# A change to a kernel

A Trainium2 kernel in Tile. Each change is traced through the code before it is run; then its result is given, and at the end why.

## The inputs

From the reference program:

~~~python
D_MODEL = 1024
BATCH = 1
SEQ = 128
DEPTH = 2
DEC_BATCH = 1
DEC_SEQ = 256
PAST_LEN = 128
GRID_W = 64
N_HEADS = 8
KV_HEADS = 2
HEAD_DIM = 64
Q_PER_KV = N_HEADS // KV_HEADS
ATTN_W = N_HEADS * HEAD_DIM
KV_W = KV_HEADS * HEAD_DIM
CONV_W = D_MODEL // 4
HYENA_W = D_MODEL // 4
MIX_W = ATTN_W + CONV_W + HYENA_W
IN_W = ATTN_W + 2 * KV_W + 2 * CONV_W + 3 * HYENA_W
WINDOW = 128
BLOCK = 128
CONV_K = 31
SHORT_K = 3
HYENA_ORDER = 2
HYENA_EMB = 33
HYENA_BANDS = (HYENA_EMB - 1) // 2
HYENA_HID = 64
D_FF = 2816
N_MOD = 9
ROPE_BASE = 10000.0
EPS = 1e-6
NEG_INF = -1e30
kernel_name = 'hybrid_prefix_diffusion_step'
F32 = jnp.float32
~~~

The reference program's inputs, by name, type and shape:

~~~text
x_prompt: float32 [1, 128, 1024]
x_sample: float32 [1, 256, 1024]
c: float32 [1, 1024]
cache_k: float32 [1, 2, 128, 2, 64]
cache_v: float32 [1, 2, 128, 2, 64]
c_ctx: float32 [1024]
w_mod: float32 [2, 1024, 9216]
b_mod: float32 [2, 9216]
g_ffn1: float32 [2, 1024]
g_mix: float32 [2, 1024]
g_ffn2: float32 [2, 1024]
g_final: float32 [1024]
w1_gate: float32 [2, 1024, 2816]
w1_up: float32 [2, 1024, 2816]
w1_down: float32 [2, 2816, 1024]
w2_gate: float32 [2, 1024, 2816]
w2_up: float32 [2, 1024, 2816]
w2_down: float32 [2, 2816, 1024]
w_in: float32 [2, 1024, 2048]
w_out: float32 [2, 1024, 1024]
attn_sink: float32 [2, 8]
conv_dw: float32 [2, 31, 256]
conv_dw_b: float32 [2, 256]
conv_ln_g: float32 [2, 256]
conv_ln_b: float32 [2, 256]
conv_pw: float32 [2, 256, 256]
hy_short_w: float32 [2, 3, 768]
hy_short_b: float32 [2, 768]
hy_w1: float32 [2, 33, 64]
hy_b1: float32 [2, 64]
hy_f1: float32 [2, 64]
hy_w2: float32 [2, 64, 64]
hy_b2: float32 [2, 64]
hy_f2: float32 [2, 64]
hy_w3: float32 [2, 64, 1024]
hy_log_decay: float32 [2, 1024]
hy_bias: float32 [2, 2, 256]
~~~

## The kernel

This version passes the check below. Parts that the changes do not touch are left out, as marked.

~~~python
import math
from contextlib import ExitStack
import numpy as np
import concourse.bacc as bacc
import concourse.bass as bass
import concourse.tile as tile
from concourse import mybir
from concourse.bass_utils import run_bass_kernel_spmd
F32 = mybir.dt.float32
F32R = mybir.dt.float32r
AF = mybir.ActivationFunctionType
ALU = mybir.AluOpType
AX = mybir.AxisListType
D, DEPTH, NP, NS, PAST = 1024, 2, 128, 256, 128
T = NP + NS
TB = T + 2
KT = D // 128
FF, NFF = 2816, 22
CK = 31
EPS = 1e-6
TWO_PI_HI = 6.28125
TWO_PI_LO = 2.0 * math.pi - TWO_PI_HI
MAGIC = 12582912.0
SEGS = ((0, NP, 0), (NP, T, 1))
CHUNK = 8
NCHUNK = DEPTH * (2 * 3 * NFF * KT + 16 * KT + 8 * KT + 4) // CHUNK
MODS = {(0, 0): (33, 15), (0, 2): (30, 5), (1, 0): (32, 5), (1, 2): (8, 0)}
HB = NP + NS + 2
HSEG = ((0, NP, 0, NP), (NP + 2, NS, NP, NS))
TIMES = (np.arange(NP), np.arange(0, NS, 2), np.arange(1, NS, 2))
TLEN = (NP, NS, NS)
W_IN_TILES = ["v0", "v1", "x10", "x11", "x20", "x21", "a0", "g0", "a1", "g1", "k", "v", "q0", "q1", "q2", "q3"]
SLOTS = {"h": 12, "hy": 4, "cv": 3, "ut": 1, "H": 1, "sw": 1, "q": 2, "kv": 2, "P": 6, "pt": 3}
HID = ["pt"] * 3 + ["kv"] * 2 + ["ut"] + ["q"] * 2 + ["P"] * 6 + ["hy"] * 3 + ["cv"] + ["H"] * 2 + ["sw"] * 2
START_TILES = ["a0", "x11", "g0", "v0"]
PROGRAM = ("v1 x10 a1 H g1 H H q1 k q0 C q3 v C q2 A C H x21 A V H C A x20 V C V H A C V C A V W W W V W V "
           "W W W W W W W W W W W W").split()
STARTUP = ("z c F F M4 D1 e M0 D2 w X0 M1 F M7 G M2 F X1 X2 M5 G M3 F X3 F F X4 F G M6 G X5 F G G F X6 X7 f G R F F S "
           "G F").split()
SPIN = (12, 3, 6)
LATE = {5: "cond", 12: "cst"}
MOD0 = {(0, 0): 5, (0, 2): 5, (1, 0): 5, (1, 2): 4}
RSTD = (3, 6)
W_ORDER = [6, 7, 4, 5, 0, 1, 3, 2]
DVE_NORM = [[], [4, 3, 2, 1, 7], [5, 7, 1, 2, 4]]
RAWJ = 4
BOOST = 94
SPLIT = 4
MBOOST = 100
PAIR = 400
RAW = 5
LAST_X = 8
NT = 6
def w_in_perm():
    cols = []
    base = {"k": 512, "v": 640, "a0": 768, "a1": 896, "g0": 1024, "g1": 1152, "v0": 1280, "v1": 1408,
            "x10": 1536, "x11": 1664, "x20": 1792, "x21": 1920}
    for n in W_IN_TILES:
        if n[0] == "q":
            j = int(n[1])
            cols += list(range(64 * j, 64 * j + 64)) + list(range(256 + 64 * j, 256 + 64 * j + 64))
        else:
            cols += list(range(base[n], base[n] + 128))
    return np.array(cols)
def w_out_perm():
    rows = []
    for j in range(4):
        rows += list(range(64 * j, 64 * j + 64)) + list(range(256 + 64 * j, 256 + 64 * j + 64))
    return np.array(rows + list(range(512, 1024)))
VEC = {}
def _vec_layout():
    off = 0
    def put(name, n):
        nonlocal off
        VEC[name] = off
        off += n
    for l in range(DEPTH):
        put(("bmod", l), 144)
        for g in ("g1", "gm", "g2"):
            put((g, l), 16)
        put(("dwb", l), 2)
        put(("lng", l), 2)
# ... lines 83 to 90 left out
NVEC = _vec_layout()
def fm(a):
    a = np.asarray(a)
    return a.reshape(-1, 128).T
def pack_vec(i):
    v = np.zeros((128, NVEC), np.float32)
    def put(name, a):
        v[:, VEC[name]:VEC[name] + a.shape[1]] = a
    for l in range(DEPTH):
        put(("bmod", l), np.repeat(fm(i["b_mod"][l]), 2, axis=1))
        for g, n in (("g1", "g_ffn1"), ("gm", "g_mix"), ("g2", "g_ffn2")):
            put((g, l), np.repeat(fm(i[n][l]), 2, axis=1))
        put(("dwb", l), fm(i["conv_dw_b"][l]))
        put(("lng", l), fm(i["conv_ln_g"][l]))
# ... lines 105 to 108 left out
        put(("sink", l), np.broadcast_to(i["attn_sink"][l].reshape(2, 4).T.reshape(1, 8), (128, 8)))
    put("mlp", np.stack([i[n].reshape(128) for n in ("hy_b1", "hy_f1", "hy_b2", "hy_f2")], axis=1))
    put("cond", np.stack([fm(i["c_ctx"]), fm(i["c"][0])], axis=2).reshape(128, 16))
    return v
CST = {}
def make_cst():
    parts, off = [], 0
    def put(name, a):
        nonlocal off
        a = np.asarray(a, np.float32)
        if a.shape[0] < 128:
            a = np.concatenate([a, np.zeros((128 - a.shape[0], a.shape[1]), np.float32)])
        CST[name] = off
        parts.append(a)
        off += a.shape[1]
    put("ident", np.eye(128))
    p = np.arange(128)
    tn = [(TIMES[i].astype(np.float32) / np.float32(TLEN[i] - 1)).astype(np.float32)[:, None] for i in range(3)]
    put("ntn", -np.concatenate(tn, axis=1))
    m0 = (p > 0).astype(np.float32)[:, None]
    put("m0", np.concatenate([m0, -m0], axis=1))
    inverse = []
    for i in range(3):
        th = np.pi * (2 * p[None, :] + 1) * TIMES[i][:, None] / (2.0 * TLEN[i])
        put(("fw", i), np.concatenate([np.cos(th), np.sin(th)], axis=1))
        inverse.append(np.concatenate([np.cos(th).T, np.sin(th).T], axis=1) / TLEN[i])
    early = off
    for i in range(3):
# ... lines 137 to 145 left out
    z = np.zeros((128, 128))
    put("mask", np.concatenate([np.where(q[None, :] >= q[:, None], 0.0, -1e30), z, z,
                                np.where(q[None, :] <= q[:, None], 0.0, -1e30), z], axis=1))
    main = off
    zs = []
    for i in range(3):
        L = np.float32(TLEN[i])
        t = TIMES[i].astype(np.float32)
        bands = np.linspace(1e-4, 15, 16, dtype=np.float32)
        a = (np.float32(2.0 * math.pi) * t[:, None] * bands[None, :] / L).astype(np.float32).astype(np.float64)
        zs.append(np.concatenate([(t / (L - 1))[:, None], np.cos(a), -np.sin(a)], axis=1))
    put("zT", np.concatenate(zs, axis=0).T)
    return np.ascontiguousarray(np.concatenate(parts, axis=1)), main, early
CST_ARR, NCST, EARLY = make_cst()
class Kernel:
    def __init__(self, ctx, tc, d):
        self.tc, self.nc, self.d = tc, tc.nc, d
        self.plan = []
        pool = lambda **k: ctx.enter_context(tc.tile_pool(**k))
        self.cp = pool(name="cp", bufs=1)
        self.sp = pool(name="sp", bufs=1)
        self.pp = pool(name="pp", bufs=1, space=bass.MemoryType.PSUM)
        self.dp = pool(name="dp", bufs=1, space=bass.MemoryType.DRAM)
        self.uid = 0
        self.cur = None
    def name(self, s):
        self.uid += 1
        return f"{s}_{self.uid}"
    def S(self, tag, shape, dt=F32):
        return self.sp.tile(list(shape), dt, tag=tag, name=self.name(tag), bufs=SLOTS[tag])
    def t(self, w=T):
        return self.sp.tile([128, w], F32, tag="t", name=self.name("t"), bufs=NT)
    def small(self, w, tag="small", bufs=10):
        return self.sp.tile([128, w], F32, tag=tag, name=self.name(tag), bufs=bufs)
    def psum(self, tag):
        return self.pp.tile([128, 512], F32, tag=tag, name=self.name(tag), bufs=2)
    def vec(self, name, i=0, n=1):
        o = VEC[name] + i
        return self.vecs[:, o:o + n]
    def cst(self, name, i=0, n=128):
        o = CST[name] + i
        return self.csts[:, o:o + n]
    def after(self, inst, other):
        if other is not None:
            self.tc.add_manual_dep(inst.ins, other.ins.name,
                                   mybir.DependencyInfo(mybir.DependencyClass.Sync, mybir.DependencyReason.DATA),
                                   reason="pairs of row or column tiles issue together")
    def raw(self, src):
        r = self.sp.tile([128, CHUNK * 128], F32, tag="raw", name=self.name("raw"), bufs=RAW)
        self.nc.sync.dma_start(out=r, in_=src)
        return r
    def blk(self, desc):
        nc = self.nc
        if self.cur is None:
            with self.tc.high_priority(offset=self.boost):
                raw = self.raw(self.d["stream"][len(self.plan)])
                hi = self.sp.tile([128, CHUNK * 128], F32R, tag="hi", name=self.name("hi"), bufs=SPLIT)
                lo = self.sp.tile([128, CHUNK * 128], F32R, tag="lo", name=self.name("lo"), bufs=SPLIT)
# ... lines 204 to 207 left out
        hi, lo = self.last_chunk = self.cur
        i = len(self.plan[-1])
        self.plan[-1].append(desc)
        if i == CHUNK - 1:
            self.cur = None
        s = slice(i * 128, i * 128 + 128)
        return hi[:, s], lo[:, s]
    def mm3(self, out, w, x, start, stop):
        nc = self.nc
        nc.tensor.matmul(out, lhsT=w[0], rhs=x[0], start=start, stop=False)
        nc.tensor.matmul(out, lhsT=w[0], rhs=x[1], start=False, stop=False)
        nc.tensor.matmul(out, lhsT=w[1], rhs=x[0], start=False, stop=stop)
    def gemm(self, cols, xs, tags, hooks={}):
        accs = [self.psum(t) for t in tags]
        for k in range(len(xs) if not hooks else KT):
            if k in hooks:
                hooks[k]()
            self.accumulate(accs, cols, k, xs[k], k == 0, k == (KT if hooks else len(xs)) - 1)
        return accs
    def accumulate(self, accs, cols, k, x, start, stop):
        for a, (w, l, j) in zip(accs, cols):
            self.mm3(a[:, :x[0].shape[1]], self.blk((w, l, k, j)), x, start, stop)
    def split(self, src, hl):
        nc = self.nc
        nc.scalar.copy(out=hl[:, 0, :], in_=src)
        nc.vector.tensor_tensor(out=hl[:, 1, :], in0=src, in1=hl[:, 0, :].bitcast(F32), op=ALU.subtract)
        return hl[:, 0, :], hl[:, 1, :]
    def mod_start(self, kb):
        nc = self.nc
        ps = self.psum("at")[:, 0:256]
        for half in range(2):
            raw = self.raw(self.d["wms"][kb, half])
            for j in range(4):
                nc.tensor.matmul(ps[32 * j:32 * j + 32, :], lhsT=self.scond[:, half * 4 + j, :],
                                 rhs=raw[:, j * 256:(j + 1) * 256], start=half == 0, stop=half == 1,
                                 tile_position=(0, 32 * j))
        row = self.t(256)
        nc.scalar.copy(out=row, in_=ps)
        tp = self.psum("at")[:, 0:256]
        for b in range(2):
            nc.tensor.transpose(tp[:, b * 128:(b + 1) * 128], row[:, b * 128:(b + 1) * 128], self.ident)
        v = tp.rearrange("p (b j i) -> p b i j", b=2, j=4, i=32)[:, :, 0:2, :]
        for kind in range(2):
            m = self.mods[0, 0, kind][:, 2 * kb:2 * kb + 2]
            nc.vector.tensor_reduce(out=m, in_=v[:, 1 - kind], axis=AX.X, op=ALU.add)
            self.mod_finish(0, 0, kind, 2 * kb, 2)
    def mod_finish(self, l, sub, kind, o, n):
        nc = self.nc
        m = self.mods[l, sub, kind][:, o:o + n]
        nc.vector.tensor_tensor(out=m, in0=m, in1=self.vec(("bmod", l), 16 * (3 * sub + kind) + o, n), op=ALU.add)
        if kind == 1:
            g = self.vec((("g1", "gm", "g2")[sub], l), o, n)
            nc.vector.scalar_tensor_tensor(out=m, in0=m, scalar=1.0, in1=g, op0=ALU.add, op1=ALU.mult)
        if kind == 2 and sub != 1:
            nc.vector.tensor_scalar(out=m, in0=m, scalar1=0.5, scalar2=None, op0=ALU.mult)
    def mod_unit(self, l, sub, kind, k):
        nc = self.nc
        assert "cond" in self.loaded
        with self.tc.high_priority(offset=MBOOST):
            raw = self.raw(self.d["wmod"][l, 8 * (3 * sub + kind) + k])
        m = self.mods[l, sub, kind]
        for ci in range(2):
            nc.vector.scalar_tensor_tensor(out=self.junk, in0=raw, scalar=1.0, in1=self.cb[:, ci, :], op0=ALU.mult,
                                           op1=ALU.mult, accum_out=m[:, 2 * k + ci:2 * k + ci + 1])
        if k == KT - 1:
            self.mod_finish(l, sub, kind, 0, 16)
    def emit_mod(self, n):
        for _ in range(n):
            if self.modq:
                self.mod_unit(*self.modq.pop(0))
    def need_mod(self, l, sub, kind):
        assert (l, sub, kind, KT - 1) not in self.modq
    def square(self, kt):
        nc = self.nc
        if kt == 0:
            self.sqs = self.sp.tile([128, T], F32, tag="sqs", name=self.name("sqs"), bufs=1)
            nc.scalar.activation(out=self.sqs, in_=self.x[kt], func=AF.Square)
        else:
            s = self.t()
            nc.scalar.activation(out=s, in_=self.x[kt], func=AF.Square)
            nc.vector.tensor_tensor(out=self.sqs, in0=self.sqs, in1=s, op=ALU.add)
    def late_rstd(self):
        box = []
        def bcast():
            self.rb = self.rstd_bcast(box[0])
        return {RSTD[0]: lambda: box.append(self.rstd_diag(self.sqs, D)), RSTD[1]: bcast}
    def rstd_cols(self, sqs, n, tag="sp"):
        nc = self.nc
        st = self.psum(tag)
        for i in range(3):
            for j, q in enumerate(sqs):
                nc.tensor.matmul(st[:, i:i + 1], lhsT=q[:, i * 128:(i + 1) * 128], rhs=self.ones[:, 0:1],
                                 start=j == 0, stop=j == len(sqs) - 1)
        v = self.small(3, "rs", 4)
        nc.vector.tensor_scalar(out=v, in0=st[:, 0:3], scalar1=1.0 / n, scalar2=EPS, op0=ALU.mult, op1=ALU.add)
        r = self.small(3, "rs", 4)
        nc.gpsimd.tensor_tensor(out=r, in0=v, in1=self.mhalf[:, 0:3], op=ALU.pow)
        return r
    def rstd_diag(self, sqs, n):
        nc = self.nc
        r = self.rstd_cols([sqs], n)
        dg = self.t()
        for i in range(3):
            nc.vector.tensor_scalar(out=dg[:, i * 128:(i + 1) * 128], in0=self.ident, scalar1=r[:, i:i + 1],
                                    scalar2=None, op0=ALU.mult)
        return dg
    def rstd_bcast(self, dg):
        nc = self.nc
        ps = self.psum("sp")
        nc.tensor.matmul(ps[:, :T], lhsT=self.ones, rhs=dg, start=True, stop=True)
        rb = self.sp.tile([128, T], F32, tag="rb", name=self.name("rb"), bufs=2)
        nc.scalar.copy(out=rb, in_=ps[:, :T])
        return rb
    def hidden(self, l, sub, k):
        nc = self.nc
        A, B = self.mods[l, sub, 1], self.mods[l, sub, 0]
# ... lines 324 to 333 left out
    def normalize(self, l, sub, k):
        nc = self.nc
        A, B = self.mods[l, sub, 1], self.mods[l, sub, 0]
        t = self.t()
        nc.vector.tensor_tensor(out=t, in0=self.x[k], in1=self.rb, op=ALU.mult)
        for a, b, ci in SEGS:
            i = 2 * k + ci
            nc.scalar.activation(out=t[:, a:b], in_=t[:, a:b], func=AF.Identity, scale=A[:, i:i + 1], bias=B[:, i:i + 1])
        return self.split(t, self.S("h", (128, 2, T), F32R))
    def scaled(self, ps, out=None):
        if out is None:
            out = self.t()
        self.nc.vector.tensor_tensor(out=out, in0=ps[:, :T], in1=self.rb, op=ALU.mult)
        return out
    def shift(self, ps, mul=None):
        b = self.small(2)
        if mul is None:
            self.nc.vector.tensor_copy(out=b, in_=ps[:, T:TB])
        else:
            self.nc.vector.tensor_scalar(out=b, in0=ps[:, T:TB], scalar1=mul, scalar2=None, op0=ALU.mult)
        return b
    def normed(self, ps, outs):
        t, b = self.scaled(ps), self.shift(ps)
        for (s, e, ci), o in zip(SEGS, outs):
            self.nc.scalar.activation(out=o, in_=t[:, s:e], func=AF.Identity, bias=b[:, ci:ci + 1])
    def residual(self, ps, l, sub, d):
        nc = self.nc
        G = self.mods[l, sub, 2]
        for a, b, ci in SEGS:
            k = 2 * d + ci
            nc.vector.scalar_tensor_tensor(out=self.x[d][:, a:b], in0=ps[:, a:b], scalar=G[:, k:k + 1],
                                           in1=self.x[d][:, a:b], op0=ALU.mult, op1=ALU.add)
        nl, ns = (l, sub + 1) if sub < 2 else (l + 1, 0)
        self.hs.append(self.hidden(nl, ns, d))
        self.square(d)
    def token_major(self, d):
        nc = self.nc
        tp = self.psum("at")
        for b in range(3):
            nc.tensor.transpose(tp[:, b * 128:(b + 1) * 128], self.x[d][:, b * 128:(b + 1) * 128], self.ident)
        nc.scalar.copy(out=self.x[d], in_=tp[:, :T])
    def blk4(self, descs):
        w = [self.blk(i) for i in descs]
        n = (len(self.plan[-1]) - 4) * 128
        hi, lo = self.last_chunk
        return hi[:, n:n + 512], lo[:, n:n + 512]
# ... lines 380 to 421 left out
    def ffn(self, l, which):
# ... lines 423 to 426 left out
        hid = []
        def split(h):
            tag = HID[len(hid)]
            if tag not in ("H", "sw"):
                hl = self.S(tag, (128, 2, T), F32R)
            elif tag != HID[len(hid) - 1]:
                self.pair = self.S(tag, (128, 2, 2, T), F32R)
                hl = self.pair[:, 0]
            else:
                hl = self.pair[:, 1]
            hid.append(self.split(h, hl))
        def act_raw(gp, up):
            s, gb = self.scaled(gp), self.shift(gp)
            h, ub = self.scaled(up), self.shift(up)
            for a, b, ci in SEGS:
                nc.scalar.activation(out=s[:, a:b], in_=s[:, a:b], func=AF.Silu, bias=gb[:, ci:ci + 1])
                nc.vector.scalar_tensor_tensor(out=h[:, a:b], in0=h[:, a:b], scalar=ub[:, ci:ci + 1], in1=s[:, a:b],
                                               op0=ALU.add, op1=ALU.mult)
            split(h)
        def act(gp, up):
            s = self.t()
            nc.scalar.activation(out=s, in_=gp[:, :T], func=AF.Silu)
            nc.vector.tensor_tensor(out=s, in0=up[:, :T], in1=s, op=ALU.mult)
            split(s)
        first = [(m, l, j) for j in range(2) for m in (g, u)]
# ... lines 452 to 490 left out
    def mix(self, l):
# ... lines 492 to 494 left out
        st = {"q": [None] * 4, "nq": 0, "cat": cat}
# ... lines 496 to 501 left out
        for n in PROGRAM:
            if n == "M":
                self.emit_mod(1)
            elif n in chains:
                next(chains[n], None)
            else:
                self.evacuate(l, n, self.gemm([col(n)], hs, ["acc"])[0], st)
        for c in chains.values():
            assert next(c, None) is None
    def evacuate(self, l, n, ps, st):
        if n[0] in "vx" and n != "v":
            key, c = n[:-1], int(n[-1])
            if key not in st:
                st[key] = self.S("hy", (128, 2, HB))
            self.short_conv(l, {"v": 0, "x1": 2, "x2": 4}[key] + c, ps, st[key][:, c, :])
        elif n[0] == "a":
            st[n] = a = self.scaled(ps)
            ab = self.shift(ps, 0.5)
            for s, e, ci in SEGS:
                self.nc.scalar.activation(out=a[:, s:e], in_=a[:, s:e], func=AF.Identity, scale=0.5,
                                          bias=ab[:, ci:ci + 1])
        elif n[0] == "g":
            if "u" not in st:
# ... lines 525 to 528 left out
        elif n == "v":
            self.attn_v(l, ps, st)
        else:
            j = int(n[1])
            if st["nq"] % 2 == 0:
# ... lines 534 to 536 left out
            self.normed(ps, [q[:, s:e] for s, e, _ in SEGS])
            self.rope(q[:, NP:T], [(slice(0, 128), q[:, NP:T])])
    def project(self, l, st):
        for g in range(2):
            accs = [self.psum(t) for t in ("acc", "S", "acc", "S")]
            cols = [("w_out", l, 4 * g + d) for d in range(4)]
            for i, k in enumerate(W_ORDER):
                self.accumulate(accs, cols, k, st["cat"][k], i == 0, i == KT - 1)
                if i < KT - 1:
                    yield
            for d, a in enumerate(accs):
                self.residual(a, l, 1, 4 * g + d)
            if g == 0:
                yield
    def halves(self, ps):
        return ps[:, NP:T].rearrange("p (e m) -> p m e", e=2)
    def parts(self, w):
        return w.rearrange("p (i c) -> p i c", i=2)
    def pairs(self, y):
        return y.rearrange("p (m e) -> p m e", e=2)
    def short_conv(self, l, i, ps, y):
        nc = self.nc
        u = self.t(HB + 2)
        nc.gpsimd.memset(u[:, 0:1], 0.0)
        nc.gpsimd.memset(u[:, NP + 1:NP + 3], 0.0)
        nc.gpsimd.memset(u[:, HB + 1:HB + 2], 0.0)
        self.normed(ps, [u[:, o + 1:o + 1 + w] for o, w, _, _ in HSEG])
        w = lambda k: self.vec(("hsw", l), 3 * i + k)
        nc.scalar.activation(out=y, in_=u[:, 0:HB], func=AF.Identity, scale=w(0), bias=self.vec(("hsb", l), i))
        for k in (1, 2):
            nc.vector.scalar_tensor_tensor(out=y, in0=u[:, k:k + HB], scalar=w(k), in1=y, op0=ALU.mult, op1=ALU.add)
    def conv_in(self, a, pg, y):
        nc = self.nc
        th, gb = self.scaled(pg), self.shift(pg, 0.5)
        for s, e, ci in SEGS:
            nc.scalar.activation(out=th[:, s:e], in_=th[:, s:e], func=AF.Tanh, scale=0.5, bias=gb[:, ci:ci + 1])
        nc.vector.scalar_tensor_tensor(out=y, in0=th, scalar=1.0, in1=a, op0=ALU.add, op1=ALU.mult)
    def dft(self, src, t):
        U = self.psum("sp")
        for ri in range(2):
            k = src[ri].shape[0]
            self.nc.tensor.matmul(U[:, ri * 256:ri * 256 + 256], lhsT=self.cst(("fw", t), 128 * ri, 128)[:k],
                                  rhs=src[ri], start=True, stop=True)
        return U
    def butterfly(self, odd, even, dif, tot):
        nc = self.nc
        nc.scalar.copy(out=dif, in_=odd)
        nc.vector.tensor_tensor(out=tot, in0=even, in1=dif, op=ALU.add)
        nc.vector.tensor_tensor(out=dif, in0=even, in1=dif, op=ALU.subtract)
    def spectral(self, l, o, u, off, box):
        nc = self.nc
        ut = self.S("ut", (128, 3, 256))
        H = self.S("H", (128, 3, 512))
        nc.sync.dma_start(out=H, in_=self.Hd[l, o])
        cols = (slice(0, NP), slice(off, off + NS, 2), slice(off + 1, off + NS, 2))
        for lo, n in ((1, 2), (0, 1)):
            tp = self.psum("sp")
            for i in range(n):
                for c in range(2):
                    k = i * 256 + c * 128
                    nc.tensor.transpose(tp[:, k:k + 128], u[:, c, cols[lo + i]], self.ident)
            nc.scalar.copy(out=ut[:, lo:lo + n, :], in_=tp[:, :n * 256].rearrange("p (n c) -> p n c", c=256))
        yield
# ... lines 600 to 602 left out
        U = self.dft(x(2), 2), self.dft(x(1), 1)
# ... lines 604 to 606 left out
        for f, W, p in ((1, tot, tot), (2, dif, dif), (0, U0, p0)):
# ... lines 608 to 615 left out
        Y = p0, q, dif
        for c in range(2):
            ps = self.psum("sp")
            for t in range(3):
                for ri in range(2):
                    k = ri * 256 + c * 128
                    nc.tensor.matmul(ps[:, t * 128:(t + 1) * 128], lhsT=Y[t][:, k:k + 128],
                                     rhs=self.cst(("iv", t), 128 * ri, 128), start=ri == 0, stop=ri == 1)
            box.append(ps)
    def hyena(self, l, st):
# ... lines 626 to 651 left out
    def conformer(self, l, st):
# ... lines 653 to 656 left out
        for c, ps in enumerate(box):
            b = self.vec(("dwb", l), c)
            nc.scalar.activation(out=y[:, c, 0:NP], in_=ps[:, 0:NP], func=AF.Identity, bias=b)
            nc.scalar.activation(out=self.pairs(y[:, c, NP:T]), in_=self.halves(ps), func=AF.Identity, bias=b)
        yield
        mu = self.psum("sp")
        for c in range(2):
            nc.tensor.matmul(mu[:, :T], lhsT=self.ones, rhs=y[:, c, :], start=c == 0, stop=c == 1)
        s = self.S("cv", (128, 2, T))
        for c in range(2):
            nc.vector.scalar_tensor_tensor(out=y[:, c, :], in0=mu[:, :T], scalar=-1.0 / 256, in1=y[:, c, :],
                                           op0=ALU.mult, op1=ALU.add)
            nc.scalar.activation(out=s[:, c, :], in_=y[:, c, :], func=AF.Square)
        nc.vector.tensor_tensor(out=s[:, 0, :], in0=s[:, 0, :], in1=s[:, 1, :], op=ALU.add)
        yield
# ... lines 672 to 676 left out
        for c in range(2):
            z, h = y[:, c, :], th[:, c, :]
            nc.vector.tensor_tensor(out=z, in0=z, in1=rb, op=ALU.mult)
            nc.scalar.activation(out=z, in_=z, func=AF.Identity, scale=self.vec(("lng", l), c),
                                 bias=self.vec(("lnb", l), c))
            nc.scalar.activation(out=h, in_=z, func=AF.Tanh, scale=0.5)
            nc.vector.scalar_tensor_tensor(out=h, in0=h, scalar=1.0, in1=z, op0=ALU.add, op1=ALU.mult)
            hl = self.S("cv", (128, 2, T), F32R)
            nc.scalar.mul(out=hl[:, 0, :], in_=h, mul=0.5)
            nc.vector.scalar_tensor_tensor(out=hl[:, 1, :], in0=h, scalar=0.5, in1=hl[:, 0, :].bitcast(F32),
                                           op0=ALU.mult, op1=ALU.subtract)
            zs.append((hl[:, 0, :], hl[:, 1, :]))
        yield
        for o, a in enumerate(self.gemm([("conv_pw", l, o) for o in range(2)], zs, ["sp", "sp"])):
            st["cat"][4 + o] = self.split(a[:, :T], self.S("cv", (128, 2, T), F32R))
    def rope(self, src, outs):
        nc = self.nc
        a, b = self.t(NS), self.t(NS)
        nc.vector.stream_shuffle(out=b, in_=src, mask=[(i + 16) % 32 for i in range(32)])
        nc.vector.tensor_tensor(out=b, in0=b, in1=self.cst("sin", 0, NS), op=ALU.mult)
        nc.vector.tensor_tensor(out=a, in0=src, in1=self.cst("cos", 0, NS), op=ALU.mult)
        for p, o in outs:
            nc.vector.tensor_tensor(out=o, in0=a[p], in1=b[p], op=ALU.add)
    def attn_k(self, l, ps, st):
        nc = self.nc
        kr = self.S("pt", (128, T))
        self.normed(ps, [kr[:, s:e] for s, e, _ in SEGS])
        nc.gpsimd.dma_start(out=self.d["nk"][l], in_=kr[:, 0:NP])
        ks = self.S("kv", (128, NS + PAST))
        st["kv"] = self.S("kv", (128, 768))
        kp = st["kv"][:, 0:NP]
        nc.scalar.copy(out=kp, in_=kr[:, 0:NP])
        nc.gpsimd.dma_start(out=ks[:, NS:NS + PAST], in_=self.d["ck"][l])
        self.rope(kr[:, NP:T], [(slice(0, 128), ks[:, 0:NS])])
        st["k"] = kp, ks
    def attn_v(self, l, ps, st):
        nc = self.nc
        vr = self.S("pt", (128, T))
        self.normed(ps, [vr[:, s:e] for s, e, _ in SEGS])
        nc.gpsimd.dma_start(out=self.d["nv"][l], in_=vr[:, 0:NP])
        tp = self.psum("at")
        for i in range(3):
            nc.tensor.transpose(tp[:, i * 128:(i + 1) * 128], vr[:, i * 128:(i + 1) * 128], self.ident)
        st["vt"] = vt = st["kv"][:, 256:768].rearrange("p (n c) -> p n c", c=128)
        nc.scalar.copy(out=vt[:, 0:3, :], in_=tp[:, 0:T].rearrange("p (n c) -> p n c", c=128))
        nc.gpsimd.dma_start(out=vt[:, 3, :], in_=self.d["cv"][l])
    def scores(self, l, st):
        nc = self.nc
        kk, st["sums"], st["probs"] = st["k"], {}, {}
        read = None
        for b in range(3):
            for js in ((0, 1, 2, 3),) if b == 0 else ((0, 1), (2, 3)):
                if b:
                    yield
                if js[0] == 0:
                    sm = self.small(40, "st", 3)
                if b == 0:
                    banks = [self.psum("S") for _ in range(2)]
                    S = {(j, g): banks[g][:, j * 128:(j + 1) * 128] for j in js for g in range(2)}
                else:
                    S = {(j, g): self.psum("at" if j % 2 else "S")[:, :384] for j in js for g in range(2)}
                kz = kk[min(b, 1)]
                for j in js:
                    for g in range(2):
                        p = slice(64 * g, 64 * g + 64)
                        first = j == js[0] and g == 0
                        with self.tc.high_priority(offset=0 if first else PAIR):
                            mm = nc.tensor.matmul(S[j, g], lhsT=st["q"][j][p, b * 128:(b + 1) * 128], rhs=kz[p],
                                                  start=True, stop=True, tile_position=(64 * g, 0),
                                                  skip_group_check=True)
                        if first:
                            self.after(mm, read)
                P = {j: self.S("P", (128, 2, 384 if b else 128)) for j in js}
                c = slice(2 * js[0], 2 * js[-1] + 2)
                if b == 0:
                    for g in range(2):
                        nc.vector.tensor_reduce(out=sm[:, g:8:2], in_=banks[g].rearrange("p (j k) -> p j k", j=4),
                                                axis=AX.X, op=ALU.max)
                for j, g in S if b else ():
                    h = 2 * j + g
                    read = nc.vector.tensor_tensor_reduce(out=P[j][:, g, :], in0=S[j, g],
                                                          in1=self.cst("mask", 256 * (2 - b), 384), scale=1.0,
                                                          scalar=-3.0e38, op0=ALU.add, op1=ALU.max,
                                                          accum_out=sm[:, h:h + 1])
                    S[j, g] = P[j][:, g, :]
                nc.vector.scalar_tensor_tensor(out=sm[:, 8:16][:, c], in0=sm[:, c], scalar=-0.125,
                                               in1=self.nsink[l][:, c], op0=ALU.mult, op1=ALU.min)
                for j, g in S:
                    h = 2 * j + g
                    e = nc.scalar.activation(out=P[j][:, g, :], in_=S[j, g], func=AF.Exp, scale=0.125,
                                             bias=sm[:, 8 + h:9 + h], accum_out=sm[:, 16 + h:17 + h])
                    if b == 0:
                        read = e
                for j in js:
                    st["probs"][b, j] = P[j]
            es, tot, inv = sm[:, 24:32], sm[:, 16:24], sm[:, 32:40]
            nc.vector.tensor_tensor(out=es, in0=sm[:, 8:16], in1=self.nsink[l], op=ALU.subtract)
            nc.scalar.activation(out=es, in_=es, func=AF.Exp)
            nc.vector.tensor_tensor(out=tot, in0=tot, in1=es, op=ALU.add)
            nc.vector.reciprocal(out=inv, in_=tot)
            for j in range(4):
                for g in range(2):
                    p, r = st["probs"][b, j][:, g, :], inv[:, 2 * j + g:2 * j + g + 1]
                    if 2 * j + g in DVE_NORM[b]:
                        nc.vector.tensor_scalar(out=p, in0=p, scalar1=r, scalar2=None, op0=ALU.mult)
                    else:
                        nc.scalar.mul(out=p, in_=p, mul=r)
            st["normed"] = b
    def values(self, l, st):
        nc = self.nc
        cat = [self.S("h", (128, 2, T), F32R) for _ in range(4)]
        for b in range(3):
            nk = 1 if b == 0 else 3
            s = slice(b * 128, b * 128 + 128)
            for k in range(nk):
                if b or k:
                    yield
                assert st["normed"] >= b
                if k == 0:
                    o = self.psum("acc" if b < 2 else "sp")
                pts = []
                for g in range(2):
                    tp = self.psum("at")
                    for j in range(4):
                        nc.tensor.transpose(tp[:, j * 128:(j + 1) * 128],
                                            st["probs"][b, j][:, g, k * 128:(k + 1) * 128], self.ident)
                    pt = self.S("pt", (128, 512))
                    copied = nc.scalar.copy(out=pt, in_=tp)
                    pts.append(pt)
                vi = 0 if b == 0 else 1 + k
                for h in range(2):
                    c = slice(256 * h, 256 * h + 256)
                    for g in range(2):
                        with self.tc.high_priority(offset=PAIR * (h + g > 0)):
                            mm = nc.tensor.matmul(o[64 * g:64 * g + 64, c], lhsT=st["vt"][:, vi, 64 * g:64 * g + 64],
                                                  rhs=pts[g][:, c], start=k == 0 and h == 0, stop=k == nk - 1,
                                                  tile_position=(0, 64 * g), skip_group_check=True)
                        if h + g == 0:
                            self.after(mm, copied)
            for j in range(4):
                oj, hl = o[:, j * 128:(j + 1) * 128], cat[j]
# ... lines 818 to 820 left out
    def hrs(self, l, si, o, c):
        i = ((l * 2 + si) * 2 + o) * 2 + c
        return self.rs[:, i:i + 1]
    def sine(self, ps, bi, fi, outs):
        nc = self.nc
        a, n, r = self.t(), self.t(), self.t()
        nc.vector.tensor_scalar(out=a, in0=ps, scalar1=self.vec("mlp", bi), scalar2=self.vec("mlp", fi),
                                op0=ALU.add, op1=ALU.mult)
        nc.vector.tensor_scalar(out=n, in0=a, scalar1=1.0 / (2 * math.pi), scalar2=MAGIC, op0=ALU.mult, op1=ALU.add)
        nc.vector.tensor_scalar(out=n, in0=n, scalar1=MAGIC, scalar2=None, op0=ALU.subtract)
        nc.vector.scalar_tensor_tensor(out=r, in0=n, scalar=-TWO_PI_HI, in1=a, op0=ALU.mult, op1=ALU.add)
        nc.vector.scalar_tensor_tensor(out=r, in0=n, scalar=-TWO_PI_LO, in1=r, op0=ALU.mult, op1=ALU.add)
        nc.vector.tensor_scalar(out=r, in0=r, scalar1=3.1415925, scalar2=-3.1415925, op0=ALU.min, op1=ALU.max)
        for out, rows in outs:
            nc.scalar.activation(out=out, in_=r[rows], func=AF.Sin)
    def load_decay(self, l, tags):
        for o in range(2):
            dec = self.S(tags[o], (128, 512))
            self.nc.sync.dma_start(out=dec, in_=self.d["ld"][l:l + 1, o * 512:(o + 1) * 512].to_broadcast([128, 512]))
            self.decay[l, o] = dec
    def filters(self):
        nc = self.nc
        p = self.psum("sp")[:, :T]
        nc.tensor.matmul(p, lhsT=self.fw[0:33, 0:128], rhs=self.fz[0:33], start=True, stop=True)
        h = self.t()
        self.sine(p, 0, 1, [(h, slice(0, 128))])
        yield
        p = self.psum("sp")[:, :T]
        nc.tensor.matmul(p, lhsT=self.fw[:, 128:256], rhs=h, start=True, stop=True)
        self.fh = self.S("cv", (128, DEPTH, T))
        self.sine(p, 2, 3, [(self.fh[64 * o:64 * o + 64, l, :], slice(64 * l, 64 * l + 64))
                            for l in range(DEPTH) for o in range(2)])
        yield
        for l in range(DEPTH):
            G = {}
            yield from self.filter_time(l, G)
            yield from self.filter_freq(l, G)
    def filter_time(self, l, G):
        nc = self.nc
        assert "early" in self.loaded
        sqs = [[], []]
        read = {}
        for t in range(3):
            tag = "at" if l and t == 1 else "sp"
            ps = [self.psum(tag) for _ in range(2)]
            hs = [self.S("P", (128, 512)) for _ in range(2)]
            for o, p in enumerate(ps):
                if t == 0:
                    nc.scalar.activation(out=self.decay[l, o], in_=self.decay[l, o], func=AF.Exp)
                nc.scalar.activation(out=hs[o], in_=self.decay[l, o], func=AF.Exp, scale=self.cst("ntn", t, 1))
                half = slice(64 * o, 64 * o + 64)
                with self.tc.high_priority(offset=PAIR * o):
                    mm = nc.tensor.matmul(p, lhsT=self.fh[half, l, t * 128:(t + 1) * 128], rhs=self.fw3[l][half],
                                          start=True, stop=True, tile_position=(64 * o, 0))
                if o == 0:
                    self.after(mm, read.get(tag))
            for o, p in enumerate(ps):
                read[tag] = nc.vector.tensor_tensor(out=hs[o], in0=hs[o], in1=p, op=ALU.mult)
            for o, h in enumerate(hs):
                if (o, t) == (1, 0):
                    big = self.S("H", (128, 3, 512))
                G[o, t] = g = big[:, t, :] if o else self.S("hy", (128, 512))
                for i in range(2):
                    nc.vector.scalar_tensor_tensor(
                        out=g[:, i * 256:(i + 1) * 256], in0=h[:, 256:512],
                        scalar=self.cst("m0", i, 1) if t < 2 else (1.0, -1.0)[i],
                        in1=h[:, 0:256], op0=ALU.mult, op1=ALU.add)
                nc.scalar.activation(out=h, in_=h, func=AF.Square)
                nc.vector.tensor_tensor(out=h[:, 0:256], in0=h[:, 0:256], in1=h[:, 256:512], op=ALU.add)
                sqs[o].append(h)
                if (o, t) != (1, 2):
                    yield
        ssum = self.psum("at")
        for o in range(2):
            nc.vector.tensor_tensor(out=sqs[o][1][:, 0:256], in0=sqs[o][1][:, 0:256], in1=sqs[o][2][:, 0:256],
                                    op=ALU.add)
            for si in range(2):
                for c in range(2):
                    i = (si * 2 + o) * 2 + c
                    nc.tensor.matmul(ssum[:, i:i + 1], lhsT=sqs[o][si][:, c * 128:(c + 1) * 128],
                                     rhs=self.ones[:, 0:1], start=True, stop=True)
        yield
        v = self.small(8, "st", 3)
        nc.vector.tensor_scalar(out=v, in0=ssum[:, 0:8], scalar1=EPS, scalar2=None, op0=ALU.add)
        nc.gpsimd.tensor_tensor(out=self.rs[:, 8 * l:8 * l + 8], in0=v, in1=self.mhalf[:, 0:8], op=ALU.pow)
    def filter_freq(self, l, G):
# ... lines 907 to 913 left out
        for o in range(3):
            H = self.S("sw", (128, 3, 512))
            if o < 2:
                src = [[G[o, t][:, ri * 256:(ri + 1) * 256] for ri in range(2)] for t in range(3)]
                U = self.dft(src[2], 2), self.dft(src[1], 1)
            else:
                U = self.psum("sp"), self.psum("sp"), self.psum("at")
                for ri in range(2):
                    for u, t in zip(U, (2, 1, 0)):
                        rows = slice(32 * t, 32 * t + 16)
                        with self.tc.high_priority(offset=PAIR * (2 * ri + 2 - t > 0)):
                            mm = nc.tensor.matmul(u[:, ri * 256:ri * 256 + 256],
                                                  lhsT=cw[rows, 512 + 128 * ri:640 + 128 * ri],
                                                  rhs=taps[rows, ri * 256:ri * 256 + 256], start=True, stop=True,
                                                  tile_position=(32 * t, 0))
                        if ri == 0 and t == 2:
                            self.after(mm, ready)
            self.butterfly(U[0], U[1], H[:, 2, :], H[:, 1, :])
            nc.scalar.copy(out=H[:, 0, :], in_=self.dft(src[0], 0) if o < 2 else U[2])
            nc.gpsimd.dma_start(out=self.Hd[l, o], in_=H)
            yield
    def load_late(self, what):
        nc = self.nc
        self.loaded.add(what)
        if what == "cst":
            nc.sync.dma_start(out=self.csts[:, EARLY:], in_=self.d["cst"][:, EARLY:NCST])
        else:
            for ci in range(2):
                nc.sync.dma_start(out=self.cb[:, ci, :], in_=self.d["crow"][ci:ci + 1].to_broadcast([128, D]))
            nc.scalar.activation(out=self.cb, in_=self.cb, func=AF.Silu)
    def spin(self, n):
        for _ in range(n):
            self.tc.keep_in_program_order(self.nc.tensor.matmul(self.idle, lhsT=self.ones, rhs=self.ones[:, 0:124],
                                                                start=True, stop=True, skip_group_check=True))
    def startup(self, cols, tags):
        nc, cp = self.nc, self.cp
        self.loaded = set()
        self.filt, self.decay, self.hs, box = self.filters(), {}, [], []
        accs = [self.psum(t) for t in tags]
        self.idle = accs[3][:, 388:512]
        self.spin(SPIN[0])
        step = 0
        for n in STARTUP:
            k = int(n[1:] or 0)
            if n == "z":
                self.fz, self.fw = self.t(), self.S("q", (128, 256))
                nc.sync.dma_start(out=self.fz, in_=self.d["cst"][:, NCST:NCST + T])
                nc.sync.dma_start(out=self.fw, in_=self.d["hw12"])
            elif n == "w":
# ... lines 963 to 969 left out
            elif n == "c":
                self.loaded.add("early")
                nc.sync.dma_start(out=self.csts[:, 128:EARLY], in_=self.d["cst"][:, 128:EARLY])
            elif n[0] == "D":
                self.spin(SPIN[k])
# ... lines 975 to 986 left out
            elif n == "S":
                self.rb = self.rstd_bcast(box[0])
            else:
                next(self.filt, None)
        assert step == KT and box
        return accs
    def run(self):
        nc, cp = self.nc, self.cp
        self.boost = 0
        self.vecs = cp.tile([128, NVEC], F32, name="vecs")
        nc.sync.dma_start(out=self.vecs, in_=self.d["vec"])
        self.csts = cp.tile([128, NCST], F32, name="csts")
        nc.sync.dma_start(out=self.csts[:, 0:128], in_=self.d["cst"][:, 0:128])
        self.ident = self.cst("ident")
        self.ones = cp.tile([128, 128], F32, name="ones")
        nc.gpsimd.memset(self.ones, 1.0)
        self.mhalf = cp.tile([128, 16], F32, name="mhalf")
        nc.gpsimd.memset(self.mhalf, -0.5)
        self.scond = cp.tile([128, KT, 32], F32, name="scond")
        nc.gpsimd.memset(self.scond, 0.0)
        nc.scalar.activation(out=self.scond[:, :, 0:2], in_=self.vec("cond", 0, 16).rearrange("p (k i) -> p k i", i=2),
                             func=AF.Silu)
        self.nsink = []
        for l in range(DEPTH):
            s = cp.tile([128, 8], F32, name=f"nsink{l}")
            nc.vector.tensor_scalar(out=s, in0=self.vec(("sink", l), 0, 8), scalar1=-1.0, scalar2=None, op0=ALU.mult)
            self.nsink.append(s)
        self.xall = cp.tile([128, KT, T], F32, name="x")
        self.x = [self.xall[:, k, :] for k in range(KT)]
        self.gd = self.dp.tile([2, D], F32, name="gd")
        self.rs = cp.tile([128, 16], F32, name="rs")
        self.Hd = self.dp.tile([DEPTH, 3, 128, 3, 512], F32, name="Hd")
        self.mods = {(l, sub, kind): cp.tile([128, 16], F32, name=f"mod{l}{sub}{kind}")
                     for l in range(DEPTH) for sub in range(3) for kind in range(3)}
        self.modq = [(l, sub, kind, k) for l in range(DEPTH) for sub in range(3) for kind in (1, 0, 2)
                     for k in range(KT)][2 * KT:]
        self.hs = []
        self.cb = cp.tile([128, 2, D], F32, name="cb")
        self.junk = cp.tile([128, D], F32, name="junk")
        for l in range(DEPTH):
            self.ffn(l, 1)
            self.mix(l)
            self.ffn(l, 2)
        assert not self.modq and self.cur is None and len(self.plan) == NCHUNK
def pack_taps(w):
    half = CK // 2
    out = np.zeros((DEPTH, 96, 768), np.float32)
    taps = np.zeros((2, half + 1, 256), np.float32)
    for l in range(DEPTH):
        taps[0] = w[l, half::-1]
        taps[1, 1:] = w[l, half + 1:]
        for t, part in enumerate((taps, taps[:, 0::2], taps[:, 1::2])):
            n = part.shape[1]
            out[l, 32 * t:32 * t + n, 0:512] = part.transpose(1, 0, 2).reshape(n, 512)
            out[l, 32 * t:32 * t + 16, 512:768] = CST_ARR[0:16, CST["fw", t]:CST["fw", t] + 256]
    return out
def pack_stream(plan, i):
    perm_in, perm_out = w_in_perm(), w_out_perm()
    w = {n: [np.asarray(i[n][l]) for l in range(DEPTH)] for n in
         ("w1_gate", "w1_up", "w1_down", "w2_gate", "w2_up", "w2_down", "w_in", "w_out", "conv_pw")}
    w["w_in"] = [a[:, perm_in] for a in w["w_in"]]
    w["w_out"] = [a[perm_out] for a in w["w_out"]]
    s = np.empty((NCHUNK, 128, CHUNK * 128), np.float32)
    for c, desc in enumerate(plan):
        for b, (n, l, kt, j) in enumerate(desc):
            s[c, :, b * 128:(b + 1) * 128] = w[n][l][kt * 128:(kt + 1) * 128, j * 128:(j + 1) * 128]
    return s
def kernel(**inputs):
    i = {k: np.ascontiguousarray(np.asarray(v)) for k, v in inputs.items()}
    nc = bacc.Bacc("TRN2", target_bir_lowering=False, num_devices=1, dynamic_dma_scratch_size=4096)
    hw12 = np.zeros((128, 256), np.float32)
    hw12[0:33, 0:64], hw12[0:33, 64:128] = i["hy_w1"][0], i["hy_w1"][1]
    hw12[0:64, 128:192], hw12[64:128, 192:256] = i["hy_w2"][0], i["hy_w2"][1]
    xs = np.concatenate([i["x_prompt"][0], i["x_sample"][0]], axis=0)
    arrays = {
        "vec": pack_vec(i),
        "cst": CST_ARR,
        "x": np.ascontiguousarray(xs.T.reshape(KT, 128, T)),
        "ck": np.ascontiguousarray(i["cache_k"][0].reshape(DEPTH, PAST, 128).transpose(0, 2, 1)),
        "cv": np.ascontiguousarray(i["cache_v"][0].reshape(DEPTH, PAST, 128)),
        "hw12": hw12,
        "hw3": np.ascontiguousarray(i["hy_w3"].reshape(DEPTH, 64, 2, 512).transpose(0, 2, 1, 3).reshape(DEPTH, 128, 512)),
        "ld": i["hy_log_decay"],
        "cw": pack_taps(i["conv_dw"]),
        "gfrow": i["g_final"][None],
        "crow": np.concatenate([i["c_ctx"][None], i["c"]], axis=0),
        "wms": np.ascontiguousarray(i["w_mod"][0][:, 0:2 * D].reshape(2, 4, 128, 2, KT, 128)[:, :, :, ::-1]
                                    .transpose(4, 0, 2, 1, 3, 5).reshape(KT, 2, 128, D)),
        "wmod": np.ascontiguousarray(i["w_mod"].transpose(0, 2, 1).reshape(DEPTH, 72, 128, D)),
    }
    d = {n: nc.dram_tensor(n, a.shape, F32, kind="ExternalInput").ap() for n, a in arrays.items()}
    d["stream"] = nc.dram_tensor("stream", (NCHUNK, 128, CHUNK * 128), F32, kind="ExternalInput").ap()
    outs = {"y": (3, 128, D), "nk": (DEPTH, 128, NP), "nv": (DEPTH, 128, NP)}
    for n, s in outs.items():
        d[n] = nc.dram_tensor(n, s, F32, kind="ExternalOutput").ap()
    with tile.TileContext(nc) as tc, ExitStack() as ctx:
        k = Kernel(ctx, tc, d)
        k.run()
    arrays["stream"] = pack_stream(k.plan, i)
    r = run_bass_kernel_spmd(nc, [arrays], core_ids=[0]).results[0]
    y = np.asarray(r["y"]).reshape(T, D)
    yp = np.ascontiguousarray(y[None, :NP])
    ys = np.ascontiguousarray(y[None, NP:])
    nk, nv = (np.ascontiguousarray(np.asarray(r[n]).transpose(0, 2, 1).reshape(1, DEPTH, NP, 2, 64))
              for n in ("nk", "nv"))
    return yp, ys, nk, nv
~~~

## The check

Each version is built for the chip and then run in the instruction-level simulator with its race detector on. The run must end, and the outputs must be finite and agree with the reference within bounds. A version can fail by a data race, a semaphore race, a deadlock, NaN or inf, wrong values, a read of memory that it has not written, or a refusal by the build. The simulator fills memory that was never written with NaN and refuses most reads of bytes that still belong to an earlier tile. Tile gives a tile its slot at its first write; tiles of one tag take their slots in the order in which the code first writes them, while other ready work may be reordered; a deadlock over slots is found when the kernel is built.

## Change 1, to the kernel above

~~~diff
--- before.py
+++ after.py
@@ -33,8 +33,8 @@
 SLOTS = {"h": 12, "hy": 4, "cv": 3, "ut": 1, "H": 1, "sw": 1, "q": 2, "kv": 2, "P": 6, "pt": 3}
 HID = ["pt"] * 3 + ["kv"] * 2 + ["ut"] + ["q"] * 2 + ["P"] * 6 + ["hy"] * 3 + ["cv"] + ["H"] * 2 + ["sw"] * 2
 START_TILES = ["a0", "x11", "g0", "v0"]
-PROGRAM = ("v1 x10 a1 H g1 H H q1 k q0 C q3 v C q2 A C H x21 A V H C A x20 V C V H A C V C A V W W W V W V "
-           "W W W W W W W W W W W W").split()
+PROGRAM = ("v1 x10 a1 H g1 H H q1 k q0 C v A C q3 q2 C A A H A H C A x21 A V x20 C V A H C V C A V W W W V V V "
+           "W W W W W W W W W W W W W").split()
 STARTUP = ("z c F F M4 D1 e M0 D2 w X0 M1 F M7 G M2 F X1 X2 M5 G M3 F X3 F F X4 F G M6 G X5 F G G F X6 X7 f G R F F S "
            "G F").split()
 SPIN = (12, 3, 6)
@@ -725,16 +725,12 @@
         kk, st["sums"], st["probs"] = st["k"], {}, {}
         read = None
         for b in range(3):
-            for js in ((0, 1, 2, 3),) if b == 0 else ((0, 1), (2, 3)):
-                if b:
+            for js in ((0,), (1,), (2,), (3,)) if b == 0 else ((0, 1), (2, 3)):
+                if b or js[0]:
                     yield
                 if js[0] == 0:
                     sm = self.small(40, "st", 3)
-                if b == 0:
-                    banks = [self.psum("S") for _ in range(2)]
-                    S = {(j, g): banks[g][:, j * 128:(j + 1) * 128] for j in js for g in range(2)}
-                else:
-                    S = {(j, g): self.psum("at" if j % 2 else "S")[:, :384] for j in js for g in range(2)}
+                S = {(j, g): self.psum("at" if j % 2 and b else "S")[:, :384 if b else 128] for j in js for g in range(2)}
                 kz = kk[min(b, 1)]
                 for j in js:
                     for g in range(2):
@@ -748,10 +744,8 @@
                             self.after(mm, read)
                 P = {j: self.S("P", (128, 2, 384 if b else 128)) for j in js}
                 c = slice(2 * js[0], 2 * js[-1] + 2)
-                if b == 0:
-                    for g in range(2):
-                        nc.vector.tensor_reduce(out=sm[:, g:8:2], in_=banks[g].rearrange("p (j k) -> p j k", j=4),
-                                                axis=AX.X, op=ALU.max)
+                for j, g in () if b else S:
+                    nc.vector.tensor_reduce(out=sm[:, 2 * j + g:2 * j + g + 1], in_=S[j, g], axis=AX.X, op=ALU.max)
                 for j, g in S if b else ():
                     h = 2 * j + g
                     read = nc.vector.tensor_tensor_reduce(out=P[j][:, g, :], in0=S[j, g],
~~~

### Trace

1. The diff, hunk by hunk.
 - `PROGRAM`: the same tile names in another order; `v` moves ahead of `q3 q2`, `A` steps are added, and `H`, `V`, `x21`, `x20` and `W` move. It touches the order of first writes for tags `P`, `S`, `at`, `acc`, `sp`, `hy` and others.
 - `scores`, loop header: block b=0 is cut from one group of four heads into four groups of one; the yield condition becomes `b or js[0]`.
 - `scores`, PSUM: b=0 takes one `S` bank per (j, g), 128 columns used, in place of two banks shared by four heads.
 - `scores`, max: the two strided `tensor_reduce` calls become one per (j, g), writing `sm[:, 2j+g]`.

2. Do the generator step counts still match `assert next(c, None) is None`?
 - scores: three yields for b=0 (j=1,2,3), two each for b=1 and b=2, seven in all, so eight `A`. The new string holds: after `v`; two after `q2 C`; one after `H`; one after `H C`; one after `x21`; one after `x20 C V`; one after `V C`. That is 8.
 - values: 1+3+3 = 7 parts. `V` appears after `x21 A`, after `x20 C`, after `H C`, after `C A`, then `V V V`: 7.
 - project: 7+1+7 = 15 yields, so 16 steps; `W W W` plus 13 is 16.
 - `C` is 7 in both strings and `H` is 6 in both. The counts agree.

3. Which segment is which `A`?
 - A1: b=0, j=0. A2: j=1. A3: j=2. A4: j=3, then the b=0 sums and normalisation, `st["normed"] = 0`.
 - A5: b=1, js=(0,1). A6: b=1, js=(2,3), then b=1 normalisation.
 - A7 and A8: b=2.
 The A/V order is A1 A2 A3 A4 A5 A6 V1 V2 A7 V3 A8 V4 V5 V6 V7. In the old order it was A1 (all of b=0), A2 (b=1, 01), V1, A3 (b=1, 23), V2 V3 A4 V4 A5 V5 V6 V7.
 `assert st["normed"] >= b`: V1 needs 0 and has 1; V2 needs 1 and has 1; V5 needs 2 and has 2 after A8. These asserts hold.

4. Do A1 to A4 read q and k tiles that exist? A1 reads `st["q"][0]`, and `q0`, `q1`, `k` precede it. A2 reads q1. A3 and A4 read q2 and q3, both evacuated just before A2. `evacuate` is partly left out where `st["q"]` is filled, but its index is `j`. Nothing is read before its writer here.

5. Are the new b=0 PSUM operands legal? `S[j, g]` is a 128-column slice of its own bank, and the two row tiles `(0,0)` and `(64,0)` write different banks. The Trainium skill's PSUM page makes software keep different row tiles out of one bank at one time, and separate banks satisfy that. The old tiling also put g in separate banks. The per-head max writes `sm` columns 2j and 2j+1, and the following line reads `sm[:, c]` with c = 2j..2j+2, exactly those columns. Across A1 to A4 all eight columns of `sm[:, 0:8]`, `sm[:, 8:16]` and `sm[:, 16:24]` are written before `es` and `tot` use them. `sm` is created when `js[0] == 0`, once per b. Values stay right.

6. Does the `read` chain hold for b=0? `read` is None for j=0; afterwards it is the last `activation` of the previous head, and `self.after(mm, read)` makes the next head's first matmul wait for an earlier instruction. It points backwards, so by itself it closes no cycle.

7. Does tag `P` (6 slots) still fit the new A/V order?
 - `P = {j: self.S("P", ...) for j in js}` gives one tile per j.
 - A1..A4: P1..P4, b=0 heads 0..3. A5: P5, P6, b=1 heads 0, 1. All six slots are held.
 - The b=0 tiles' last readers are the transposes in V1: `nc.tensor.transpose(tp[...], st["probs"][b, j][:, g, ...], self.ident)` with b=0, for j=0..3 and g=0,1. None of P1..P4 is released before these.
 - A6 asks for P7 and P8 (b=1 heads 2, 3). Their first write is `tensor_tensor_reduce(out=P[j][:, g, :], in0=S[j, g], ...)`. With six slots in use, P7 and P8 need two of P1..P4 released (P5, P6 are read only later still, from V2).
 - In the old order V1 stood between the b=1 halves: 4+2 = 6, V1 frees 4, and the second half then takes 2.
 So A6's reduces wait on V1's transposes. That alone is not a deadlock, since PE could run V1 first.

8. Can V1's transposes run while A6's reduces wait? They write `tp = self.psum("at")`, and `psum` gives each tag `bufs=2`.
 - A6's PSUM tiles: `self.psum("at" if j % 2 and b else "S")`. For b=1, j=2 takes two `S` tiles and j=3 takes two `at` tiles (g=0 and g=1).
 - Their matmuls are first writes in code order before V1's `tp`, so both `at` slots go to A6 head 3 before V1. A5's head 1 had the previous two `at` tiles; its reduces write P6, which has a slot, so these are released and A6's matmuls proceed.
 - A6 head 3's `at` tiles are read only by the `tensor_tensor_reduce` into `P[3]`, that is P8; afterwards the code rebinds `S[j, g] = P[j][:, g, :]`. Until that reduce runs, neither `at` slot is free.
 - V1's first `tp` therefore waits for the reduce into P8; the reduce into P8 waits for a `P` slot; a `P` slot waits for V1's transposes.
 The ring closes: V1 transpose → `at` slot → reduce into P8 → `P` slot → V1 transpose.

9. Could reordering break the ring? It would need V1's `tp` to be first written before A6's `at` tiles, but tiles of one tag are first written in code order. The `high_priority(offset=PAIR)` on A6's matmuls only pulls them earlier. Could another holder of a `P` slot let go? All six live `P` tiles at that point are P1..P6. The hidden parts of `hyena`, `conformer` and `spectral` could only claim more `P` or `at` tiles, not release these. So the cycle does not hang on unseen lines.

10. The remaining places, briefly.
 - H5 now precedes `x21`, where before it followed it. `hyena` is left out, so whether H5 reads `st["x2"]` or allocates an `hy` tile is not shown; no verdict rests on it.
 - `v` moved ahead of `q3` and `q2`: `attn_v` takes `pt` and fills `st["kv"][:, 256:768]`, which `attn_k` allocated earlier; the `pt` order kr, vr is unchanged, and V1's `pt` tiles come later.
 - `W` steps 1 to 3 use W_ORDER 6, 7, 4. The `C` steps, all seven, precede them, and cat[0..3] are first needed at the fifth `W`, after V7.

11. Weighing. The head-by-head split of b=0 computes the right values and its PSUM use is sound. The schedule string, however, puts the second b=1 score half ahead of V1. Eight `P` tiles are then wanted against six slots, while both `at` banks that V1 needs are held by that half. The cycle lies on every schedule that keeps tag order, and a slot deadlock is found when the kernel is built, before any value exists. The forecast is a deadlock in the first `mix`.

Verdict before the run: it deadlocks (chance of passing: 4 in 100).

### Result

The version deadlocked.

~~~text
DeadlockException: Deadlock detected!
Tile hi_796_4612 (needed by I-4614, InstTensorCopy from kernel.py::204) is waiting for a slot of tag 'hi' of pool 'sp' (bufs=4); all of that tag's slots are held by hi_720_4227, hi_758_4392, hi_777_4489, hi_793_4582.
Tile P_707_4170 (needed by I-4172, InstCustomDveAnt from kernel.py::751) is waiting for a slot of tag 'P' of pool 'sp' (bufs=6); all of that tag's slots are held by P_644_3867, P_671_4010, P_674_4020, P_681_4043, P_693_4106, P_694_4107.
Tile at_714_4198 (needed by I-4199, InstMatmult from kernel.py::795) is waiting for a slot of tag 'at' of pool 'pp' (bufs=2); all of that tag's slots are held by at_705_4164, at_706_4165.
Tile raw_822_4811 (needed by I-4812, InstDMACopy from kernel.py::195) is waiting for a slot of tag 'raw' of pool 'sp' (bufs=5); all of that tag's slots are held by raw_795_4610, raw_798_4640, raw_813_4721, raw_816_4751, raw_819_4781.
If the tiles on a line above must be live at the same time, raise bufs= for their tag or give some of them another tag.
  line 1076, in kernel: with tile.TileContext(nc) as tc, ExitStack() as ctx:
~~~

## Trying a fix

Steps 7 and 8 found this ring: `P_707_4170` is the first `P` tile of A6, the six holders are P1 to P6, and `at_714_4198` is V1's transpose tile behind `at_705_4164` and `at_706_4165`. A8 ahead of V4 repeats the slip: four b=1 tiles plus A7's two already fill `P`.

~~~diff
--- before.py
+++ after.py
@@ -34,5 +34,5 @@
 HID = ["pt"] * 3 + ["kv"] * 2 + ["ut"] + ["q"] * 2 + ["P"] * 6 + ["hy"] * 3 + ["cv"] + ["H"] * 2 + ["sw"] * 2
 START_TILES = ["a0", "x11", "g0", "v0"]
-PROGRAM = ("v1 x10 a1 H g1 H H q1 k q0 C v A C q3 q2 C A A H A H C A x21 A V x20 C V A H C V C A V W W W V V V "
+PROGRAM = ("v1 x10 a1 H g1 H H q1 k q0 C v A C q3 q2 C A A H A H C A x21 V A x20 C V A H C V C V A W W W V V V "
            "W W W W W W W W W W W W W").split()
 STARTUP = ("z c F F M4 D1 e M0 D2 w X0 M1 F M7 G M2 F X1 X2 M5 G M3 F X3 F F X4 F G M6 G X5 F G G F X6 X7 f G R F F S "
~~~

V1 now frees four `P` slots before A6 asks for two, and V4 frees the b=1 tiles before A8, so live `P` tiles peak at six. The counts stay at eight `A` and seven `V`; V2 still follows A6 and V5 follows A8, so the `normed` asserts hold. The risk is the moved H6 step, now after A7 with all six `P` slots taken, since `hyena` is partly left out. It likely needs none of them. Chance of passing: 84 in 100.

The patched version passed the check.

The pass confirms that with V1 ahead of A6, and V4 ahead of A8, the schedule builds and the values agree; the patched version was not run on a chip. The patch cures the fault. It gives up the change's early placing of A6 and A8 but keeps the head-by-head b=0 scores. The count of seven `V` given before the run is right: the patched string holds seven. The patch moves V1 ahead of A6, and at A8 it moves V4 ahead of A8. So V4 precedes A8, and V5, V6 and V7 follow the three `W` steps. `values` has seven parts, one for each `V`. H6 came after A7 through change 1 already; the patch did not move it. The move of V4 ahead of A8 was not tested alone. That `hyena` needs no `P` tile was a guess at left-out lines, which the pass does not prove.

## Why change 1 failed

The rule that decides the case is that a tag's slots go out in the code order of first writes, up to `bufs`, so a later tile cannot overtake an earlier one that waits. It comes from Tile's slot allocation. Before the change, `PROGRAM` put a `V` between the two halves of b=1, and finished the values of b=1 before the second half of b=2.

On a chip. The build stops while the instructions are being ordered, so no program exists and nothing reaches a chip.

The trace in hindsight. The forecast was right. Step 8 decided it, on step 7's count of six held `P` slots, and both hold. Step 7's aside that P5 and P6 are read only from V2 is inexact: the exponentials in A5 and the normalisation in A6 read them before that, which frees neither slot sooner. The trace did not list A8 ahead of V4, where the same count recurs. Step 9's view of the hidden parts rested on left-out lines; the listed holders bear it out. Step 10's doubt about the fifth `H` is settled for the patched version, which keeps it ahead of `x21` and passes. Step 11's "in the first `mix`" is not named by the message.

To carry over. When a schedule string or generator order is changed, count the slots of each shared tag at every step, and check whether the step that frees one tag needs a slot of another tag that a blocked step already holds.
